# A change to a kernel

A Trainium2 kernel in Tile. Each change is traced through the code before it is run; then its result is given, and at the end why.

## The inputs

From the reference program:

~~~python
D_MODEL = 1024
BATCH = 1
SEQ = 256
DEPTH = 1
D_MIX = D_MODEL
D_CONV = D_MIX // 2
CONV_GROUPS = 8
D_GLA = D_MIX - D_CONV
GLA_HEADS = 4
HEAD_V = D_GLA // GLA_HEADS
HEAD_K = HEAD_V // 2
D_GLA_K = GLA_HEADS * HEAD_K
GATE_RANK = 16
GATE_NORMALIZER = 16.0
CHUNK = 64
D_FF = 2816
CONV_WIDTH = 3
EPS = 1e-6
SPLIT_SIZES = (D_CONV, D_CONV, D_CONV,
               D_GLA_K, D_GLA_K, D_GLA, D_GLA,
               GATE_RANK, GATE_RANK)
D_IN = sum(SPLIT_SIZES)
DEPTH_2 = 2
HEAD_DIM = 64
N_HEADS_TOTAL = D_MODEL // HEAD_DIM
N_HEADS_FOX = N_HEADS_TOTAL // 2
N_HEADS_SB = N_HEADS_TOTAL - N_HEADS_FOX
N_HEADS_SWA = N_HEADS_TOTAL
N_KV_SWA = max(1, N_HEADS_SWA // 8)
WINDOW = 128
Q_BLOCK = 128
ROPE_THETA = 500000.0
ROPE_DIM = HEAD_DIM // 4
D_FF_2 = ((8 * D_MODEL // 3 + 127) // 128) * 128
N_EXPERTS = 8
TOP_K = 2
D_FF_EXPERT = 7 * D_MODEL // 2
D_PLE = 256
LN_EPS = 1e-5
N_EVEN = (DEPTH_2 + 1) // 2
N_ODD = DEPTH_2 // 2
DEEPNORM_ALPHA = (2.0 * DEPTH_2) ** 0.25
def setup_inputs(seed=0):
    out = dict(first_inputs(seed))
    for name, value in second_inputs(seed + 1).items():
        if name != "x":
            out[name + "_2"] = value
    return out
def setup_inputs(seed=0):
    import zlib
    import numpy as np
    out = dict(_drawn_inputs(seed))
    spreads = {}
    factors = {'gate_bias_fwd': 3.655, 'gate_bias_bwd': 3.135, 'c_sinks_2': 7.821, 'router_b_2': 6.476}
    for name, (base, spread) in spreads.items():
        noise = np.random.default_rng([zlib.crc32(name.encode()), seed]).standard_normal(out[name].shape)
        drawn = base * np.exp(spread * noise) if base else spread * noise
        out[name] = jnp.asarray(drawn.astype(out[name].dtype))
    for name, factor in factors.items():
        out[name] = (out[name] * factor).astype(out[name].dtype)
    return out
~~~

## The kernel

This version passes the check below. Parts that the changes do not touch are left out, as marked.

~~~python
from contextlib import ExitStack
import numpy as np
import concourse.bass as bass
import concourse.tile as tile
from concourse import mybir
from concourse._compat import with_exitstack
F32 = mybir.dt.float32
F32R = mybir.dt.float32r
I32 = mybir.dt.int32
AF = mybir.ActivationFunctionType
ALU = mybir.AluOpType
AX = mybir.AxisListType
PSUM = bass.MemoryType.PSUM
P = 128
T = 256
D = 1024
NB = D // P
NFF = 2816 // P
NE = 8
# ... lines 20 to 22 left out
ALPHA = 4.0 ** 0.25
NEG = -1.0e30
GW = 2048
class Cols:
    def __init__(self):
        self.n = 0
        self.at = {}
    def add(self, name, n):
        self.at[name] = (self.n, self.n + n)
        self.n += n
# ... lines 33 to 57 left out
    def put(name, v):
        a, b = CONST.at[name]
        c[:, a:b] = v
# ... lines 61 to 106 left out
def _pack(w, cols, kg=4):
# ... lines 108 to 123 left out
def _pack_inputs(x):
    a = {k: np.asarray(v) for k, v in x.items()}
    s = np.zeros((P, SMALL.n), np.float32)
    def put(name, v):
        lo, hi = SMALL.at[name]
        s[:, lo:hi] = v
# ... lines 130 to 150 left out
    moe_gu = a["moe_w_gate_up_2"][0].reshape(NE, 2, 4, P, 2, 7, 512)
    moe_gu = cu(moe_gu.transpose(0, 5, 1, 4, 3, 2, 6)).reshape(NE * 28, P, GW)
# ... lines 153 to 155 left out
    pp = np.concatenate([_pack(a["ple_w_proj_2"][i], _units(0, 1024, 1024)) for i in range(2)])
    return {
        "xt": cu(a["x"][0].T.reshape(NB, P, T).transpose(1, 0, 2)),
        "x": cu(a["x"][0].reshape(2, P, D)),
        "rep": cu(np.stack([a["norm_mix_post"][0], a["norm_ffn_post"][0], a["ln_mix_g_2"][0], a["ln_mix_b_2"][0],
                            a["ln_ffn_g_2"][0], a["ln_ffn_b_2"][0], a["ln_mix_g_2"][1], a["ln_mix_b_2"][1],
                            a["ln_ffn_g_2"][1], a["ln_ffn_b_2"][1]])),
        "pt": cu(a["p_2"][:, 0].transpose(0, 2, 1).reshape(2, 2, P, T).transpose(0, 2, 1, 3)),
# ... lines 164 to 174 left out
        "c_qkv": _pack(a["c_w_qkv_2"][0], [[(1024, 1280)], [(0, 512)], [(512, 1024)]]),
        "c_out": _pack(a["c_w_out_2"][0], _units(0, 1024)),
        "ple_g": pe, "ple_p": pp,
        "moe_gu": moe_gu, "moe_dn": moe_dn,
    }
DUMP = None
@with_exitstack
# ... lines 182 to 188 stand in the diff
    st = ctx.enter_context(tc.tile_pool(name="st", bufs=2))
    gbctx = tc.tile_pool(name="gb", bufs=1, side="right")
    gbp = gbctx.__enter__()
    tctx = tc.tile_pool(name="tmp", bufs=3, side="right")
    tmp = tctx.__enter__()
    mmp = ctx.enter_context(tc.tile_pool(name="mmp", bufs=4, space=PSUM))
    atp = ctx.enter_context(tc.tile_pool(name="atp", bufs=4, space=PSUM))
    def dump(name, ap):
        if DUMP is not None and name in DUMP:
            nc.gpsimd.dma_start(DUMP[name], ap)
    def bank(name="at"):
        return atp.tile([P, 512], F32, name=name, tag="at")
    X = fix.tile([P, 2, D], F32, name="X")
    gb = gbp.tile([P, 2, D], F32, name="gb")
    ictx = tc.tile_pool(name="inp", bufs=1)
    inp = ictx.__enter__()
    yctx = tc.tile_pool(name="yp", bufs=1, side="right")
    yp = yctx.__enter__()
    xt = yp.tile([P, NB, T], F32, name="xt", tag="y2_h")
    cut = SMALL.at["w_fa"][0]
    small1 = tmp.tile([P, cut], F32, name="small1", bufs=1)
    small2 = fix.tile([P, SMALL.n - cut], F32, name="small2")
    cparts = {}
    def load_const(part, pool):
        a, b = CONST_PARTS[part]
        t = pool.tile([P, b - a], F32, name="cst_" + part)
        nc.scalar.dma_start(t, A["const"][:, a:b])
# ... lines 216 to 220 left out
    def load_gb(i, n, gb=gb):
        nc.sync.dma_start(gb[:, 0:n], A["rep"][i:i + n].unsqueeze(0).to_broadcast([P, n, D]))
# ... lines 223 to 225 left out
    def C(name):
        a, b = CONST.at[name]
        for part, (lo, hi) in CONST_PARTS.items():
            if lo <= a < hi:
                return cparts[part][:, a - lo:b - lo]
    def SM(name, k=None):
        a, b = SMALL.at[name]
        src, o = (small1, 0) if b <= cut else (small2, cut)
        return src[:, a - o:b - o] if k is None else src[:, a - o + k:a - o + k + 1]
    def load_masks(pool, names):
        a, b = MASK.at[names[0]][0], MASK.at[names[-1]][1]
        t = pool.tile([P, b - a], I32, name="msk")
        nc.scalar.dma_start(t, A["mask"][:, a:b])
        return {n: t[:, MASK.at[n][0] - a:MASK.at[n][1] - a] for n in names}
    ident, ones = C("ident"), C("ones")
    queue = [("w_in", g) for g in range(12)] + [("w_out", g) for g in (0, 2, 1, 3)]
    queue += [("w_up", g) for g in range(22)] + [("w_down", g) for g in range(12)]
    queue += [("ab_in", g) for g in range(12)] + [("ab_out", g) for g in (0, 2, 1, 3)]
    queue += [("ffn_gu", g) for g in range(22)] + [("ffn_dn", g) for g in range(12)]
    queue += [("ple_p", 0)] + [("ple_g", g) for g in range(4)]
    queue += [("c_qkv", g) for g in range(5)] + [("c_out", g) for g in (0, 2, 1, 3)]
    moe_queue = []
    for half in range(2):
        blocks = [(e, j) for e in range(4 * half, 4 * half + 4) for j in range(7)]
        for up, down in zip(blocks + [None], [None] + blocks):
            if up is not None:
# ... lines 252 to 270 stand in the diff
            self.stop = len(self.halves)
            self.fine = set()
            self.aside = set()
        def pool_of(self, i):
            if self.turn is None or i < self.turn[0]:
                return 0
            return 1 if (i - self.turn[1]) % (self.pools[0][1] + self.pools[1][1]) < self.pools[1][1] else 0
        def load(self):
            while len(self.raws) < self.cap:
                i = len(self.raws)
# ... lines 281 to 294 stand in the diff
                i, h = self.halves[n]
                self.load()
                hi = hlp.tile([P, GW // 2], F32R, name="wh")
                lo = hlp.tile([P, GW // 2], F32R, name="wl")
                step = GW // 8 if i in self.fine else GW // 2
                for c in range(0, GW // 2, step):
                    raw = self.raws[i][:, h * GW // 2 + c:h * GW // 2 + c + step]
                    S.activation(hi[:, c:c + step], raw, AF.Copy)
                    (nc.gpsimd if n in self.aside else V).tensor_tensor(
                        lo[:, c:c + step], raw, hi[:, c:c + step], op=ALU.subtract)
                self.parts.append((hi, lo))
                if n + 1 == len(self.halves) or self.halves[n + 1][0] != i:
# ... lines 307 to 312 stand in the diff
    class Granule:
        def __init__(self, stream, n):
            self.s, self.n = stream, n
        def get(self, h):
            self.s.split(self.n + h + 1 + AHEAD)
            return self.s.parts[self.n + h]
        def free(self, h):
            assert self.s.done == self.n + h
            self.s.done += 1
    main = Stream(queue, RAW)
    for n, key in enumerate(queue[1:], 1):
        if queue[n - 1][0] != key[0] and queue[n - 1][0] in ("w_out", "w_down", "ab_out", "ffn_dn", "c_out"):
            main.aside |= {main.first[n] + 1, main.first[n] + 3}
        if queue[n - 1][0] == "c_out" and key[0] != "c_out":
            main.aside |= {main.first[n] + i for i in range(4)}
    main.fine |= {0, 1, len(queue) - 6, len(queue) - 5}
    stream = [main]
    def granule(key):
        return stream[0].take(key)
    def mm3(o, lh, ll, rh, rl, start, stop):
        TE.matmul(o, lh, rl, start=start, stop=False)
        TE.matmul(o, lh, rh, start=False, stop=False)
        TE.matmul(o, ll, rh, start=False, stop=stop)
    class Split:
        def __init__(self, pool, n, name, tag=None):
            if isinstance(tag, tuple):
                self.h, self.l = (pool.tile([P, n, T], F32R, name=name, tag=t) for t in tag)
                return
            if tag is not None:
                both = pool.tile([P, n, 2, T], F32R, name=name, tag=tag)
                self.h, self.l = both[:, :, 0], both[:, :, 1]
                return
            self.h = pool.tile([P, n, T], F32R, name=name + "_h")
            self.l = pool.tile([P, n, T], F32R, name=name + "_l")
        def put(self, k, src, n=1, parts=slice(0, P)):
            dst_h, dst_l = self.h[parts, k:k + n], self.l[parts, k:k + n]
            S.activation(dst_h, src, AF.Copy)
            V.tensor_tensor(dst_l, src, dst_h, op=ALU.subtract)
    put_off = []
# ... lines 352 to 360 left out
    def proj(key, kb, a, evac, n=512):
        nm = n // P
        banks = [mmp.tile([P, 2, T], F32, name="mm") for _ in range((nm + 1) // 2)]
# ... lines 364 to 369 left out
        for half in range(0, nk, per):
# ... lines 371 to 386 left out
        for tt in range(2):
# ... lines 388 to 401 left out
    def proj_tok(key, kb, a, evac, u=0, pair=None):
        banks = [mmp.tile([P, 512], F32, name="mm") for _ in range(2)]
# ... lines 404 to 411 left out
    def proj_cross(key, a, evac):
        banks = [None, None]
        for u in range(2):
            banks[u] = [mmp.tile([P, 512], F32, name="mm") for _ in range(2)]
            yield from _tok([(granule(key), banks[u], 0, 4, u)], a, NB, evac)
        yield from _tok([(granule(key), banks[u], 4, 4, u) for u in range(2)], a, NB, evac)
    def run(*gens):
        for g in gens:
            for _ in g:
                pass
# ... lines 422 to 434 left out
    def rsqrt(v, n, which, name, scale=1.0, while_=None):
# ... lines 436 to 438 left out
        S.activation(y, v, AF.Sqrt, scale=4.0 * scale, bias=eps[:, which:which + 1])
# ... lines 440 to 448 left out
        V.scalar_tensor_tensor(y, t, 3.0, y, op0=ALU.add, op1=ALU.mult)
# ... lines 450 to 454 left out
        ps = bank()
# ... lines 456 to 460 left out
    class Sums:
# ... lines 462 to 464 left out
        def add(self, col, src, w):
            for tt in range(2):
                self.n += 1
                TE.matmul(self.ps[:, 2 * col + tt:2 * col + tt + 1], src[:, tt * P:tt * P + P], w,
                          start=(self.n == 1), stop=(self.n == 2 * self.total))
# ... lines 470 to 472 left out
    def sq_of(src, n=1):
# ... lines 474 to 478 left out
    def turn_in(tt, then, halves=(0, 1)):
        for h in halves:
            def turn(h=h):
# ... lines 482 to 492 left out
    def split_in(a, tt, halves=(0, 1)):
        turn_in(tt, split_half(a, tt), halves)
    class PreNorm:
# ... lines 496 to 500 left out
        def put(self, k, src, ts_=slice(0, T)):
            g = SM(self.g, k)
            S.activation(self.a.h[:, k, ts_], src, AF.Copy, scale=g)
            V.scalar_tensor_tensor(self.a.l[:, k, ts_], src, g, self.a.h[:, k, ts_], op0=ALU.mult, op1=ALU.subtract)
# ... lines 505 to 515 left out
        def sums(self):
# ... lines 517 to 527 left out
    def post_rms(row, pool, tag, then):
# ... lines 529 to 532 left out
        def evac(u, tt, ps):
            cs = slice(u * 512, u * 512 + 512)
# ... lines 535 to 537 left out
            if u == 1:
# ... lines 539 to 541 left out
                for q in range(2):
                    cs = slice(q * 512, q * 512 + 512)
# ... lines 544 to 548 left out
        S.activation(dst, src, AF.Copy, scale=w1)
# ... lines 550 to 559 left out
    with tc.tile_pool(name="gla", bufs=1, side="right") as gp, tc.tile_pool(name="gla2", bufs=2, side="right") as gp2:
# ... lines 561 to 574 left out
        V.tensor_tensor(wlr_l, wlr, wlr_h, op=ALU.subtract)
# ... lines 576 to 610 left out
        V.tensor_tensor(R2, R, R, op=ALU.mult)
# ... lines 612 to 614 left out
        for tt in range(2):
            pre = bank()
            TE.matmul(pre, lra[:, tt * P:tt * P + P], gaug, start=True, stop=True)
            t = gp2.tile([P, 512], F32, name="gt", tag="scm")
# ... lines 619 to 694 left out
        def head_out(h, sm_):
# ... lines 696 to 700 left out
            for d in range(2):
                for c in range(4):
# ... lines 703 to 705 left out
                    cs = slice(c * 64, c * 64 + 64)
# ... lines 707 to 724 left out
    with tc.tile_pool(name="mo", bufs=1, side="right") as mo:
# ... lines 726 to 746 left out
    with tc.tile_pool(name="cgv", bufs=2, side="right") as cgp:
        def conv_evac(j):
            got = {}
# ... lines 750 to 761 left out
        first = [mmp.tile([P, 512], F32, name="mm") for _ in range(2)]
# ... lines 763 to 779 left out
        for tt in range(2):
# ... lines 781 to 790 left out
    with tc.tile_pool(name="mo", bufs=1, side="right") as mo:
# ... lines 792 to 797 left out
    class LayerNorm:
        def __init__(self, row, then, gb=gb):
            if row is not None:
                load_gb(row, 2)
            sqrt_soon()
            self.then, self.gb = then, gb
            self.st = st.tile([P, 2, 2, 6], F32, name="ln_st")
        def evac(self, u, tt, ps):
            xs = X[:, tt, u * 512:u * 512 + 512]
            V.scalar_tensor_tensor(xs, xs, ALPHA, ps, op0=ALU.mult, op1=ALU.add)
            self.sums(u, tt)
        def sums(self, u, tt):
            V.bn_stats(self.st[:, tt, u], X[:, tt, u * 512:u * 512 + 512])
            if u == 1:
                self.scale(tt, self.mean(tt))
                self.then(tt)
        def mean(self, tt):
            mv = st.tile([P, 2], F32, name="ln_mv")
            V.bn_aggr(mv, self.st[:, tt])
            return rsqrt(mv[:, 1:2], 1, 1, "ln", while_=lambda: self.centre(tt, mv))
        def centre(self, tt, mv):
            for u in range(2):
                cs = slice(u * 512, u * 512 + 512)
                V.scalar_tensor_tensor(X[:, tt, cs], X[:, tt, cs], mv[:, 0:1], self.gb[:, 0, cs],
                                       op0=ALU.subtract, op1=ALU.mult)
        def scale(self, tt, r):
            for u in range(2):
                cs = slice(u * 512, u * 512 + 512)
                V.scalar_tensor_tensor(X[:, tt, cs], X[:, tt, cs], r, self.gb[:, 1, cs], op0=ALU.mult, op1=ALU.add)
    class Ple:
        def __init__(self, pool, p, pp):
            self.pool, self.p, self.pp = pool, p, pp
        def side(self):
            g = granule("ple_p")
            banks = [[mmp.tile([P, 512], F32, name="mm") for _ in range(2)] for _ in range(2)]
            for k in range(2):
                hi, lo = g.get(k)
                for u in range(2):
                    w = slice(u * 512, u * 512 + 512)
                    for tt in range(2):
                        ts_ = slice(tt * P, tt * P + P)
                        mm3(banks[u][tt], self.p.h[:, k, ts_], self.p.l[:, k, ts_], hi[:, w], lo[:, w],
                            start=(k == 0), stop=(k == 1))
                        if k == 1:
                            S.activation(self.pp[:, tt, w], banks[u][tt], AF.Copy)
                    if u == 1:
                        g.free(k)
                    flush_once()
                    yield
        def gate(self, a, then):
            def evac(u, tt, ps):
                cs = slice(u * 512, u * 512 + 512)
                t = self.pool.tile([P, 512], F32, name="sg", tag="sg", bufs=2)
                S.activation(t, ps, AF.Sigmoid)
                V.tensor_tensor(t, t, self.pp[:, tt, cs], op=ALU.mult)
                V.tensor_tensor(X[:, tt, cs], X[:, tt, cs], t, op=ALU.add)
                then(u, tt)
            for u in range(2):
                yield from proj_tok("ple_g", NB, a, evac, u, pair=0)
# ... lines 857 to 870 left out
    with tc.tile_pool(name="att", bufs=1, side="right") as ap_, tc.tile_pool(name="att2", bufs=3, side="right") as aw:
# ... lines 872 to 894 left out
        V.tensor_tensor(wfa_l, wfa, wfa_h, op=ALU.subtract)
# ... lines 896 to 903 left out
        S.activation(ft, ft, AF.Exp, scale=-1.0)
        S.activation(ft, ft, AF.Ln, bias=1.0)
        V.tensor_scalar(lfT, pf[:8, :T], b_f, 0.0, op0=ALU.add, op1=ALU.min)
        V.tensor_tensor(lfT, lfT, ft, op=ALU.subtract)
# ... lines 908 to 910 left out
        pt = bank()
        for tt in range(2):
# ... lines 913 to 950 left out
        def turned(h, e):
            pt = bank()
# ... lines 953 to 1017 left out
        ln = LayerNorm(2, lambda tt: split_in(a, tt))
# ... lines 1019 to 1032 left out
    with tc.tile_pool(name="cgv", bufs=2, side="right") as cgp:
        u0 = hid.tile([P, 2, T], F32, name="u0")
        def evac_first(u, tt, ps):
            S.activation(u0[:, tt], ps[:, 0:T], AF.Silu)
            V.tensor_tensor(u0[:, tt], u0[:, tt], ps[:, T:], op=ALU.mult)
            if tt == 1:
                def back():
                    pb = atp.tile([P, 2, T], F32, name="ub", tag="at")
# ... lines 1041 to 1044 left out
                put_off.append(back)
        run(proj_tok("ffn_gu", NB, a, evac_first, pair=0))
        for j in range(1, 11):
# ... lines 1048 to 1054 left out
            run(proj("ffn_gu", NB, a, evac))
    with tc.tile_pool(name="ple", bufs=1) as pl:
        pt = pl.tile([P, 2, T], F32, name="pt")
        nc.scalar.dma_start(pt, A["pt"][0])
        pts = Split(pl, 2, "pts")
        pts.put(0, pt, 2)
        ple = Ple(pl, pts, pl.tile([P, 2, D], F32, name="pp"))
        a = Split(inp, NB, "a")
        ln = LayerNorm(4, lambda tt: split_in(a, tt))
# ... lines 1064 to 1069 stand in the diff
        dump("x4", X)
        a2 = Split(hid2, NB, "a2")
        run(ple.gate(a, lambda u, tt: split_in(a2, tt, (u,))))
        flush()
    a = a2
    dump("x5", X)
# ... lines 1076 to 1087 stand in the diff
    onesb = fix.tile([P, P], BF, name="onesb")
    V.tensor_copy(strib, C("stri"))
    V.tensor_copy(onesb, ones)
    with tc.tile_pool(name="swa", bufs=1, side="right") as ap_, tc.tile_pool(name="swa2", bufs=3, side="right") as aw:
        load_const("swa", ap_)
        qT = ap_.tile([P, NB, T], F32, name="qT", tag="qT")
        kT = ap_.tile([P, 2, T], F32, name="kT")
        vT = ap_.tile([P, T], F32, name="vT")
        vt = ap_.tile([P, 2, P], F32, name="vt")
        def rope(dst, n):
            pr = bank()
            TE.matmul(pr[:, :n * T], C("rot"), dst, start=True, stop=True)
            t = aw.tile([P, n, T], F32, name="rt", bufs=1)
            V.tensor_tensor(t, pr[:, :n * T].rearrange("p (n t) -> p n t", n=n),
                            C("sin").unsqueeze(1).to_broadcast([P, n, T]), op=ALU.mult)
            V.tensor_tensor(dst, dst, C("cos").unsqueeze(1).to_broadcast([P, n, T]), op=ALU.mult)
            V.tensor_tensor(dst, dst, t, op=ALU.add)
        def evac_kv(j, ps):
            S.activation(kT[:, 0], ps[:, 0], AF.Copy)
            S.activation(vT, ps[:, 1], AF.Copy)
            def more():
                rope(kT[:, 0:1], 1)
                pv = bank()
                for tt in range(2):
                    TE.transpose(pv[:, tt * P:tt * P + P], vT[:, tt * P:tt * P + P], ident)
                S.activation(vt, pv[:, :T].rearrange("p (a b) -> p a b", a=2), AF.Copy)
                def swap():
                    pk = bank()
# ... lines 1116 to 1138 left out
        def swa_values(h, w):
# ... lines 1140 to 1145 left out
            if r == 1:
                src = po[kv * 64:kv * 64 + 64]
                for i in range(2):
                    o_.put(blk, src[:, i:i + 1], 1, slice(i * 64, i * 64 + 64))
        o_ = Split(hid2, NB, "a2")
        xT = []
        wrg = fix.tile([P, 64], F32, name="wrg")
        wrb = fix.tile([P, 64], F32, name="wrb")
        rg = fix.tile([P, 8], F32, name="rg")
        rb = fix.tile([P, 8], F32, name="rb")
        def router():
            w8 = SM("w_router").rearrange("p (k e) -> p k e", e=8)
            for o, v in ((wrg, "ln_r_g"), (wrb, "ln_r_b")):
                V.tensor_tensor(o.rearrange("p (k e) -> p k e", e=8), w8,
                                SM(v).unsqueeze(2).to_broadcast([P, 8, 8]), op=ALU.mult)
            def sums():
                ps = bank()
                TE.matmul(ps[:, 0:64], ones, wrg, start=True, stop=False)
                TE.matmul(ps[:, 64:128], ones, wrb, start=False, stop=True)
                V.tensor_reduce(rg, ps[:, 0:64].rearrange("p (k e) -> p e k", e=8), axis=AX.X, op=ALU.add)
                V.tensor_reduce(rb, ps[:, 64:128].rearrange("p (k e) -> p e k", e=8), axis=AX.X, op=ALU.add)
                V.tensor_scalar(rg, rg, -1.0, None, op0=ALU.mult)
                V.tensor_tensor(rb, rb, SM("b_router"), op=ALU.add)
            put_off.append(sums)
        router()
        class RoutedNorm(LayerNorm):
            def sums(self, u, tt):
                V.bn_stats(self.st[:, tt, u], X[:, tt, u * 512:u * 512 + 512])
                if not xT:
                    xT.append(ap_.tile([P, NB, T], F32, name="xT", tag="qT"))
                def then(h, ps):
# ... lines 1177 to 1216 stand in the diff
        def fill():
            count[0] += 1
            if count[0] <= 10:
                F.step(1)
                if count[0] == 10:
                    flush()
            elif count[0] > 26 and count[0] <= 34:
                F2.step(1)
        pipelined(16, swa_scores, turned, swa_values, fill)
# ... lines 1226 to 1259 stand in the diff
                V.tensor_scalar(oh, place, n, None, op0=ALU.is_equal)
                V.tensor_tensor(t8, oh, lg, op=ALU.mult)
                V.tensor_reduce(m, t8, axis=AX.X, op=ALU.add)
            V.tensor_tensor(m2, m2, m1, op=ALU.subtract)
            S.activation(m2, m2, AF.Exp)
            V.tensor_scalar(ga, m2, 1.0, None, op0=ALU.add)
            V.reciprocal(ga, ga)
            V.tensor_tensor(m2, m2, ga, op=ALU.mult)
# ... lines 1268 to 1292 stand in the diff
                self.rk, self.e, self.xg = rk, e, xg
                self.cs = slice((e % 2) * P, (e % 2) * P + P)
                self.hts, self.py = [], []
                self.gT = mw.tile([P, T], F32R, name="gT")
                self.gs = mw.tile([P, 1], F32, name="gslot")
            def gates(self):
                e, rk = self.e, self.rk
                gt_ = mw.tile([P, 2, P], F32, name="gtok", bufs=1)
                for tt in range(2):
                    V.tensor_scalar(gt_[:, tt], iota, rk[:, tt, e:e + 1], sel8[:, tt, e:e + 1],
                                    op0=ALU.is_equal, op1=ALU.mult)
                def turn():
                    pt = bank()
                    for tt in range(2):
                        TE.matmul(pt[:, T:T + 1], gt_[:, tt], comb[:, tt, e:e + 1], start=(tt == 0), stop=(tt == 1))
                    pt2 = bank()
                    for tt in range(2):
                        TE.transpose(pt2[:, tt * P:tt * P + P], gt_[:, tt], ident)
                    S.activation(self.gs, pt[:, T:T + 1], AF.Copy)
                    S.activation(self.gT, pt2[:, :T], AF.Copy)
                put_off.append(turn)
            def up(self, j, before=iter(()), soon=False):
                pg = mmp.tile([P, 512], F32, name="mm")
                pu = mmp.tile([P, 512], F32, name="mm")
                for kh in range(2):
                    if kh == 1:
                        run(before)
                    for ps in (pg, pu):
                        g = granule("moe_gu")
                        for half in range(2):
                            hi, lo = g.get(half)
                            for k in range(2):
                                kk, w = 4 * kh + 2 * half + k, slice(k * 512, k * 512 + 512)
                                mm3(ps, self.xg[:, kk, 0, self.cs], self.xg[:, kk, 1, self.cs], hi[:, w], lo[:, w],
                                    start=(kk == 0), stop=(kk == 7))
# ... lines 1328 to 1334 stand in the diff
                    V.tensor_tensor(sg, sg, pu, op=ALU.mult)
                    put_off.append(turn)
                def turn():
                    pt = bank()
                    for q in range(4):
                        TE.transpose(pt[:, q * P:q * P + P], sg[:, q * P:q * P + P], ident)
                    if soon:
                        split(pt)
                    else:
                        put_off.append(lambda: split(pt))
                def split(pt):
                    hh = mh.tile([P, 4, P], F32R, name="hh")
                    hl = mh.tile([P, 4, P], F32R, name="hl_")
                    pv = pt.rearrange("p (a b) -> p a b", a=4)
                    S.activation(hh, pv, AF.Copy)
                    V.tensor_tensor(hl, pv, hh, op=ALU.subtract)
                    self.hts.append((hh, hl))
                if soon:
                    act()
                else:
                    put_off.append(act)
            def down(self, j, after=iter(())):
                if not self.py:
                    self.py = [bank(), bank()]
                for q in range(2):
                    g = granule("moe_dn")
                    for half in range(2):
                        hi, lo = g.get(half)
                        kk = 2 * q + half
                        hh, hl = self.hts[j]
                        for n in range(2):
                            w = slice(n * 512, n * 512 + 512)
                            mm3(self.py[n], hh[:, kk], hl[:, kk], hi[:, w], lo[:, w],
                                start=(j == 0 and kk == 0), stop=(j == 6 and kk == 3))
# ... lines 1369 to 1375 stand in the diff
                    yh = mh.tile([P, 4, P], F32R, name="hh").rearrange("p a b -> p (a b)")
                    yl = mh.tile([P, 4, P], F32R, name="hl_").rearrange("p a b -> p (a b)")
                    S.activation(yh, self.py[n], AF.Copy, scale=self.gs)
                    V.scalar_tensor_tensor(yl, self.py[n], self.gs, yh, op0=ALU.mult, op1=ALU.subtract)
                    ys.append((yh, yl))
                def scatter():
                    for tt in range(2):
                        for u in range(2):
                            ps = bank()
# ... lines 1385 to 1398 stand in the diff
                ex = Expert(rk, e, xg)
                ex.up(0, coming)
                if before is not None:
# ... lines 1402 to 1425 stand in the diff
            stream[0] = Stream(moe_queue, RAW)
            V.tensor_scalar(R8["rank2"], rank, -float(P), None, op0=ALU.add)
            for half in range(2):
                experts(R8["rank2"], half)
                flush()
# ... lines 1431 to 1460 stand in the diff
    from concourse.bass_utils import run_bass_kernel_spmd as _run
    packed = _pack_inputs(inputs)
    nc = _bacc.Bacc("TRN2", target_bir_lowering=False, num_devices=1)
    arrays, A = {}, {}
    for name, a in packed.items():
        a = np.ascontiguousarray(a)
        arrays[f"in_{name}_dram"] = a
        A[name] = nc.dram_tensor(f"in_{name}_dram", a.shape, mybir.dt.from_np(a.dtype), kind="ExternalInput").ap()
    out = nc.dram_tensor("out_0_dram", (2, P, D), F32, kind="ExternalOutput").ap()
    with _tile.TileContext(nc) as tc:
        block_kernel(tc, A, out)
    r = _run(nc, [arrays], core_ids=[0])
    got = r.results[0]["out_0_dram"]
    return np.ascontiguousarray(got).reshape(1, T, D)
~~~

## The check

Each version is built for the chip and then run in the instruction-level simulator with its race detector on. The run must end, and the outputs must be finite and agree with the reference within bounds. A version can fail by a data race, a semaphore race, a deadlock, NaN or inf, wrong values, a read of memory that it has not written, or a refusal by the build. The simulator fills memory that was never written with NaN and refuses most reads of bytes that still belong to an earlier tile. Tile gives a tile its slot at its first write; tiles of one tag take their slots in the order in which the code first writes them, while other ready work may be reordered; a deadlock over slots is found when the kernel is built. The race detector takes semaphore waits and drains, with what follows from them, as order. Queue order serves between TensorE's matmuls and transposes, except in the row-tile case below; on another engine it does not order a compute instruction's write after an earlier compute instruction's read, whatever the distance. It also counts as data races, when nothing orders them, two engines on one PSUM bank and 32-partition quadrant, reads included; two matmuls from different row tiles of one tiling mode into one bank and quadrant; and two Pool instructions in which different Q7 cores both read or both write the same 16 partitions, the cores being counted from each operand's start partition. A wait on an engine's compute instruction covers its earlier compute instructions. Most reads of SBUF or PSUM bytes last written under another tensor's name are refused, padding included.

## Change 1, to the kernel above

~~~diff
--- before.py
+++ after.py
@@ -182,7 +182,7 @@
 def block_kernel(ctx: ExitStack, tc: tile.TileContext, A: dict, out: bass.AP):
     nc = tc.nc
     V, S, TE = nc.vector, nc.scalar, nc.tensor
-    RAW, MORE, HALVES, AHEAD = 5, 8, 4, 3
+    RAW, MORE, HALVES, AHEAD = 5, 9, 4, 3
     fix = ctx.enter_context(tc.tile_pool(name="fix", bufs=1))
     rawp = ctx.enter_context(tc.tile_pool(name="raw", bufs=RAW))
     hlp = ctx.enter_context(tc.tile_pool(name="hl", bufs=HALVES))
@@ -252,19 +252,21 @@
                 moe_queue += [("moe_gu", up[0] * 28 + 4 * up[1] + g) for g in range(4)]
             if down is not None:
                 moe_queue += [("moe_dn", down[0] * 14 + 2 * down[1] + g) for g in range(2)]
-    moe_at = len(queue)
-    queue += moe_queue + [("ple_p", 1)] + [("ple_g", g) for g in range(4, 8)]
+    queue += moe_queue[:6] + [("rep", 6)] + moe_queue[6:]
+    queue += [("rep", 8), ("room", 0), ("ple_p", 1)] + [("ple_g", g) for g in range(4, 8)]
     short = {("w_down", 5), ("w_down", 11), ("ffn_dn", 5), ("ffn_dn", 11)}
     class Stream:
         def __init__(self, queue, depth):
             self.q, self.at, self.raws, self.used = queue, 0, [], {}
             self.halves = []
             for i, kg in enumerate(queue):
-                self.halves += [(i, 0)] if kg in short else [(i, 0), (i, 1)]
+                if kg[0] not in ("rep", "room"):
+                    self.halves += [(i, 0)] if kg in short else [(i, 0), (i, 1)]
             self.first = {}
             for n, (i, h) in enumerate(self.halves):
                 self.first.setdefault(i, n)
             self.parts, self.done, self.whole = [], 0, 0
+            self.hold = len(queue)
             self.pools = [(rawp, depth)]
             self.turn = None
             self.cap = len(queue)
@@ -281,14 +283,20 @@
                 n = self.pool_of(i)
                 pool, bufs = self.pools[n]
                 used = self.used.setdefault(n, [])
-                if len(used) >= bufs and used[-bufs] >= self.whole:
+                if len(used) >= bufs and used[-bufs] >= min(self.whole, self.hold):
                     return
                 used.append(i)
                 raw = pool.tile([P, GW], F32, name="raw")
                 key, g = self.q[i]
                 w = GW // 2 if (key, g) in short else GW
-                nc.sync.dma_start(raw[:, :w], A[key][g][:, :w])
+                if key == "rep":
+                    load_gb(g, 2, raw.rearrange("p (n d) -> p n d", n=2))
+                elif key != "room":
+                    nc.sync.dma_start(raw[:, :w], A[key][g][:, :w])
                 self.raws.append(raw)
+        def other(self, item):
+            self.load()
+            return self.raws[self.q.index(item)].rearrange("p (n d) -> p n d", n=2)
         def split(self, upto):
             while len(self.parts) < min(upto, self.stop) and len(self.parts) - self.done < HALVES:
                 n = len(self.parts)
@@ -307,6 +315,8 @@
                     self.whole = i + 1
                 self.load()
         def take(self, key):
+            while self.q[self.at][0] in ("rep", "room"):
+                self.at += 1
             assert self.q[self.at][0] == key, (self.q[self.at], key)
             self.at += 1
             return Granule(self, self.first[self.at - 1])
@@ -1064,6 +1074,7 @@
         for u in range(2):
             run(proj_tok("ffn_dn", NFF, h_, ln.evac, u, pair=4 if u else None))
         hctx.__exit__(None, None, None)
+        gbctx.__exit__(None, None, None)
         hctx = tc.tile_pool(name="hid2", bufs=1, side="right")
         hid2 = hctx.__enter__()
         run(ple.side())
@@ -1076,12 +1087,15 @@
     ictx.__exit__(None, None, None)
     rawx = ctx.enter_context(tc.tile_pool(name="rawx", bufs=MORE))
     main.pools.append((rawx, MORE))
-    main.turn = (len(main.raws), moe_at + len(moe_queue) // 2)
+    main.turn = (len(main.raws), queue.index(("moe_gu", 4 * 28)))
+    main.hold = queue.index(("rep", 6))
     main.cap = main.turn[1] + MORE
     main.stop = main.first[main.turn[1]]
     load_const("moe", fix)
     R8 = {n: fix.tile([P, 2, 8], F32, name=n) for n in ("lg", "place", "sel8", "comb", "rank", "rank2")}
     lg, place, sel8, comb, rank = (R8[n] for n in ("lg", "place", "sel8", "comb", "rank"))
+    cnt = fix.tile([P, 1], F32, name="cnt")
+    cnti = fix.tile([P, 1], I32, name="cnti")
     BF = mybir.dt.bfloat16
     selb = fix.tile([P, 2, 8], BF, name="selb")
     strib = fix.tile([P, P], BF, name="strib")
@@ -1177,40 +1191,49 @@
                     S.activation(xT[0][:, 4 * h:4 * h + 4, tt * P:tt * P + P], ps, AF.Copy)
                 turn_in(tt, then, (u,))
                 if u == 1:
-                    put_off.append(lambda: put_off.append(lambda: self.logits(tt)))
                     mv = st.tile([P, 2], F32, name="ln_mv")
                     V.bn_aggr(mv, self.st[:, tt])
                     r = rsqrt(mv[:, 1:2], 1, 1, "ln")
-                    self.todo.append((tt, mv, r))
-                    if tt == 0:
-                        put_off.append(lambda: self.centre(0, mv))
-                        put_off.append(lambda: self.scale(0, r))
-            def logits(self, tt):
-                lp = bank()
+                    put_off.append(lambda: put_off.append(lambda: self.logits(tt, mv, r)))
+                    put_off.append(lambda: self.norm(tt, mv, r))
+            def norm(self, tt, mv, r):
+                for u in range(2):
+                    cs = slice(u * 512, u * 512 + 512)
+                    V.tensor_scalar(X[:, tt, cs], X[:, tt, cs], mv[:, 0:1], r, op0=ALU.subtract, op1=ALU.mult)
+            def logits(self, tt, mv, r):
+                lp = mmp.tile([P, 512], F32, name="mm")
                 for k in range(NB):
                     TE.matmul(lp[:, 0:8], xT[0][:, k, tt * P:tt * P + P], wrg[:, k * 8:k * 8 + 8],
                               start=(k == 0), stop=(k == NB - 1))
-                self.lps.append(lp)
-            def route(self):
-                for (tt, mv, r), lp in zip(self.todo, self.lps):
-                    l = lg[:, tt]
-                    V.scalar_tensor_tensor(l, rg, mv[:, 0:1], lp[:, 0:8], op0=ALU.mult, op1=ALU.add)
-                    V.scalar_tensor_tensor(l, l, r, rb, op0=ALU.mult, op1=ALU.add)
-                ge = st.tile([P, 2, 8, 8], F32, name="rt_ge", bufs=1)
-                gt = st.tile([P, 2, 8, 8], F32, name="rt_gt", bufs=1)
-                for tt in range(2):
-                    l = lg[:, tt]
-                    other, own = l.unsqueeze(1).to_broadcast([P, 8, 8]), l.unsqueeze(2).to_broadcast([P, 8, 8])
-                    V.tensor_tensor(ge[:, tt], other, own, op=ALU.is_ge)
-                    V.tensor_tensor(gt[:, tt], other, own, op=ALU.is_gt)
-                before = C("before").rearrange("p (a b) -> p a b", a=8).unsqueeze(1).to_broadcast([P, 2, 8, 8])
-                V.tensor_tensor(ge, ge, before, op=ALU.mult)
+                put_off.append(lambda: self.route(tt, mv, r, lp))
+            def route(self, tt, mv, r, lp):
+                l = lg[:, tt]
+                V.scalar_tensor_tensor(l, rg, mv[:, 0:1], lp[:, 0:8], op0=ALU.mult, op1=ALU.add)
+                V.scalar_tensor_tensor(l, l, r, rb, op0=ALU.mult, op1=ALU.add)
+                ge = st.tile([P, 8, 8], F32, name="rt_ge", bufs=1)
+                gt = st.tile([P, 8, 8], F32, name="rt_gt", bufs=1)
+                other, own = l.unsqueeze(1).to_broadcast([P, 8, 8]), l.unsqueeze(2).to_broadcast([P, 8, 8])
+                V.tensor_tensor(ge, other, own, op=ALU.is_ge)
+                V.tensor_tensor(gt, other, own, op=ALU.is_gt)
+                V.tensor_tensor(ge, ge, C("before").rearrange("p (a b) -> p a b", a=8), op=ALU.mult)
                 V.tensor_tensor(gt, gt, ge, op=ALU.max)
-                V.tensor_reduce(place, gt, axis=AX.X, op=ALU.add)
-                V.tensor_scalar(selb, place, 1.5, None, op0=ALU.is_lt)
-                V.tensor_scalar(sel8, place, 1.5, None, op0=ALU.is_lt)
-        ln = RoutedNorm(6, None)
-        ln.todo, ln.lps = [], []
+                V.tensor_reduce(place[:, tt], gt, axis=AX.X, op=ALU.add)
+                V.tensor_scalar(selb[:, tt], place[:, tt], 1.5, None, op0=ALU.is_lt)
+                V.tensor_scalar(sel8[:, tt], place[:, tt], 1.5, None, op0=ALU.is_lt)
+        def ranks(tt):
+            pk = mmp.tile([P, 512], F32, name="mm")
+            if tt == 0:
+                TE.matmul(pk[:, 0:8], strib, selb[:, 0], start=True, stop=True)
+            else:
+                TE.matmul(pk[:, 0:8], onesb, selb[:, 0], start=True, stop=False)
+                TE.matmul(pk[:, 0:8], strib, selb[:, 1], start=False, stop=False)
+                TE.matmul(pk[:, 8:16], onesb, selb[:, 0], start=False, stop=False)
+                TE.matmul(pk[:, 8:16], onesb, selb[:, 1], start=False, stop=True)
+            V.tensor_copy(rank[:, tt], pk[:, 0:8])
+            if tt == 1:
+                V.tensor_reduce(cnt, pk[:, 8:16], axis=AX.X, op=ALU.max)
+                V.tensor_copy(cnti, cnt)
+        ln = RoutedNorm(None, None)
         F = Fill(proj("c_qkv", NB, a, evac_q(1)))
         count = [0]
         F2 = Fill(proj_cross("c_out", o_, ln.evac))
@@ -1226,34 +1249,12 @@
         F2.drain()
         dump("o2", o_.h)
         flush()
-        ln.route()
-        ln.centre(1, ln.todo[1][1])
-        ln.scale(1, ln.todo[1][2])
     hctx.__exit__(None, None, None)
-    gbctx.__exit__(None, None, None)
-    dump("x6", X)
     with tc.tile_pool(name="moe", bufs=1, side="right") as mp, tc.tile_pool(name="moe2", bufs=2, side="right") as mw, \
             tc.tile_pool(name="moeh", bufs=3, side="right") as mh:
-        XH = mp.tile([P, 2, D], F32R, name="XH")
-        XL = mp.tile([P, 2, D], F32R, name="XL")
-        pk = bank()
-        TE.matmul(pk[:, 0:8], strib, selb[:, 0], start=True, stop=False)
-        TE.matmul(pk[:, 8:16], onesb, selb[:, 0], start=False, stop=False)
-        TE.matmul(pk[:, 8:16], strib, selb[:, 1], start=False, stop=False)
-        TE.matmul(pk[:, 16:24], onesb, selb[:, 0], start=False, stop=False)
-        TE.matmul(pk[:, 16:24], onesb, selb[:, 1], start=False, stop=True)
-        V.tensor_copy(rank, pk[:, 0:16].rearrange("p (t h) -> p t h", t=2))
-        for tt in range(2):
-            for kh in range(2):
-                cs = slice(kh * 512, kh * 512 + 512)
-                S.activation(XH[:, tt, cs], X[:, tt, cs], AF.Copy)
-                (V if kh else nc.gpsimd).tensor_tensor(XL[:, tt, cs], X[:, tt, cs], XH[:, tt, cs], op=ALU.subtract)
+        Y = mp.tile([P, 2, D], F32, name="Y")
         iota = C("iota")
-        cnt = mp.tile([P, 1], F32, name="cnt")
-        cnti = mp.tile([P, 1], I32, name="cnti")
         def gates():
-            V.tensor_reduce(cnt, pk[:, 16:24], axis=AX.X, op=ALU.max)
-            V.tensor_copy(cnti, cnt)
             oh1, oh2, t8 = (mp.tile([P, 2, 8], F32, name=n) for n in ("oh1", "oh2", "t8"))
             m1, m2, ga = (mp.tile([P, 2, 1], F32, name=n) for n in ("m1", "m2", "ga"))
             for oh, m, n in ((oh1, m1, 0.0), (oh2, m2, 1.0)):
@@ -1268,25 +1269,48 @@
             V.tensor_tensor(oh1, oh1, ga.to_broadcast([P, 2, 8]), op=ALU.mult)
             V.tensor_tensor(oh2, oh2, m2.to_broadcast([P, 2, 8]), op=ALU.mult)
             V.tensor_tensor(comb, oh1, oh2, op=ALU.add)
-            nc.gpsimd.tensor_scalar(X, X, ALPHA, None, op0=ALU.mult)
-        def gather(rk, ep):
-            oh = mw.tile([P, 2, 2, P], F32R, name="oh")
-            for i in range(2):
-                for tt in range(2):
+            gain = main.other(("rep", 6))
+            for tt in range(2):
+                nc.gpsimd.tensor_tensor(Y[:, tt], X[:, tt], gain[:, 0], op=ALU.mult)
+                nc.gpsimd.tensor_tensor(Y[:, tt], Y[:, tt], gain[:, 1], op=ALU.add)
+            main.hold = len(queue)
+            touched.clear()
+        touched = {0}
+        def gather(rk, ep, wait=None):
+            oh = mw.tile([P, 2, 2, P], F32, name="oh", bufs=1)
+            xg = mp.tile([P, NB, 2, T], F32R, name="xg", tag="xg")
+            def slots(tt):
+                for i in range(2):
                     e = 2 * ep + i
                     V.tensor_scalar(oh[:, tt, i], iota, rk[:, tt, e:e + 1], sel8[:, tt, e:e + 1],
                                     op0=ALU.is_equal, op1=ALU.mult)
-            xg = mp.tile([P, NB, 2, T], F32R, name="xg", tag="xg")
-            for k in range(NB):
-                ps = atp.tile([P, 2, T], F32, name="xgp", tag="at")
-                for n, src in enumerate((XH, XL)):
-                    for tt in range(2):
-                        TE.matmul(ps[:, n], src[:, tt, k * P:k * P + P], oh[:, tt].rearrange("p a b -> p (a b)"),
-                                  start=(n == 0 and tt == 0), stop=(n == 1 and tt == 1))
-                if k % 2:
-                    V.tensor_copy(xg[:, k], ps)
+            def products(ps, b, tt):
+                for i in range(2):
+                    k = 2 * b + i
+                    TE.matmul(ps[:, i], X[:, tt, k * P:k * P + P], oh[:, tt].rearrange("p a b -> p (a b)"),
+                              start=(tt == 0 and i == 0), stop=(tt == 1 and i == 1))
+            def room():
+                return atp.tile([P, 2, T], F32, name="xgp", tag="at")
+            slots(0)
+            if wait is not None:
+                banks = [room() for _ in range(4)]
+                for b in range(4):
+                    products(banks[b], b, 0)
+                wait()
+            slots(1)
+            for b in range(4):
+                if wait is None:
+                    ps = room()
+                    products(ps, b, 0)
                 else:
-                    S.activation(xg[:, k], ps, AF.Copy)
+                    ps = banks[b]
+                products(ps, b, 1)
+                v = mw.tile([P, 2, T], F32, name="v", tag="sg")
+                for i in range(2):
+                    S.activation(v[:, i], ps[:, i], AF.Identity, scale=SM("ln_r_g", 2 * b + i),
+                                 bias=SM("ln_r_b", 2 * b + i))
+                S.activation(xg[:, 2 * b:2 * b + 2, 0], v, AF.Copy)
+                V.tensor_tensor(xg[:, 2 * b:2 * b + 2, 1], v, xg[:, 2 * b:2 * b + 2, 0], op=ALU.subtract)
                 yield xg
         class Expert:
             def __init__(self, rk, e, xg):
@@ -1328,7 +1352,6 @@
                             g.free(half)
                         flush_once()
                         next(before, None)
-                        next(before, None)
                 sg = mw.tile([P, 512], F32, name="sg")
                 def act():
                     S.activation(sg, pg, AF.Silu)
@@ -1369,7 +1392,6 @@
                         g.free(half)
                     flush_once()
                     next(after, None)
-                    next(after, None)
             def finish(self, last=None):
                 ys = []
                 for n in range(2):
@@ -1385,14 +1407,18 @@
                             cs = slice(u * 512, u * 512 + 512)
                             for n, y in enumerate(ys[u]):
                                 TE.matmul(ps, self.gT[:, tt * P:tt * P + P], y, start=(n == 0), stop=(n == 1))
-                            V.tensor_tensor(X[:, tt, cs], X[:, tt, cs], ps, op=ALU.add)
+                            if not touched:
+                                V.scalar_tensor_tensor(Y[:, tt, cs], Y[:, tt, cs], ALPHA, ps, op0=ALU.mult, op1=ALU.add)
+                            else:
+                                V.tensor_tensor((Y if last is None else X)[:, tt, cs], Y[:, tt, cs], ps, op=ALU.add)
                             if last is not None:
                                 last(u, tt)
+                    touched.add(0)
                 put_off.append(scatter)
-        def experts(rk, half, end=None):
+        def experts(rk, half, wait=None, end=None):
             ep = 2 * half
-            coming = gather(rk, ep)
-            for _ in range(4):
+            coming = gather(rk, ep, wait)
+            for _ in range(2):
                 xg = next(coming)
             before = None
             for e in range(4 * half, 4 * half + 4):
@@ -1402,24 +1428,26 @@
                     before.down(6)
                     before.finish()
                 ex.gates()
+                if e % 4 == 3 and end is not None:
+                    end.load()
                 for j in range(1, 7):
                     ex.up(j, soon=(j == 6 and e % 4 == 3))
                     if j == 6 and e % 4 == 1:
                         coming = gather(rk, ep + 1)
                         got = []
-                        ex.down(5, (got.append(next(coming)) for _ in range(4)))
+                        ex.down(5, (got.append(next(coming)) for _ in range(2)))
                         xg = got[0]
-                    elif j == 6 and e % 4 == 3 and end is not None:
-                        last, after = end()
-                        ex.down(5, after)
-                        run(after)
                     else:
                         ex.down(j - 1)
                 before = ex
-            before.down(6)
-            before.finish(last if end is not None else None)
+            if end is None:
+                before.down(6)
+                before.finish()
+            else:
+                before.down(6, end.split_p())
+                before.finish(end.norm().sums)
         put_off.append(gates)
-        experts(rank, 0)
+        experts(rank, 0, lambda: ranks(1))
         flush()
         most = nc.values_load(cnti[0:1, 0:1], min_val=0, max_val=T)
         with tc.If(most > P):
@@ -1431,30 +1459,32 @@
         stream[0] = main
         main.cap, main.stop = len(queue), len(main.halves)
         main.load()
-        tail = []
-        def end():
-            gb = mp.tile([P, 2, D], F32, name="gb", tag="XH")
-            load_gb(8, 2, gb)
-            pt = mw.tile([P, 2, T], F32, name="pt", tag="sg")
-            nc.gpsimd.dma_start(pt, A["pt"][1])
-            pts = Split(mw, 2, "pts", ("oh", "oh"))
-            tail.append(Ple(mw, pts, mp.tile([P, 2, D], F32, name="pp", tag="XL")))
-            def split_p():
-                pts.put(0, pt, 2)
+        class End:
+            def load(self):
+                self.pt = mw.tile([P, 2, T], F32, name="pt", tag="oh", bufs=1)
+                nc.gpsimd.dma_start(self.pt, A["pt"][1])
+                self.a = None
+            def split_p(self):
+                pts = Split(mw, 2, "pts", ("sg", "sg"))
+                self.ple = Ple(mw, pts, main.other(("room", 0)))
                 yield
-            def split_tail(tt):
-                if len(tail) == 1:
-                    tail.append(Split(mp, NB, "a", "xg"))
-                split_in(tail[1], tt)
-            return LayerNorm(None, split_tail, gb).sums, split_p()
-        experts(rank, 1, end)
+                pts.put(0, self.pt, 2)
+                yield
+            def norm(self):
+                def split(tt):
+                    if self.a is None:
+                        self.a = Split(mp, NB, "a", "xg")
+                    split_in(self.a, tt)
+                return LayerNorm(None, split, main.other(("rep", 8)))
+        end = End()
+        experts(rank, 1, end=end)
         def out_half(u, tt):
             cs = slice(u * 512, u * 512 + 512)
             nc.sync.dma_start(out[tt, :, cs], X[:, tt, cs])
-        run(tail[0].side())
-        while len(tail) == 1:
+        run(end.ple.side())
+        while end.a is None:
             flush_once()
-        run(tail[0].gate(tail[1], out_half))
+        run(end.ple.gate(end.a, out_half))
 def kernel(**inputs):
     import concourse.bacc as _bacc
     import concourse.tile as _tile
~~~

### Trace

1. The diff, hunk by hunk.
- Constants: MORE goes from 8 to 9 (`rawx` slots).
- Queue: `("rep", 6)` enters after six MoE granules; `("rep", 8)` and `("room", 0)` enter before `("ple_p", 1)`. `halves` skips them, and `hold` is added.
- `load`: the reuse test takes `min(self.whole, self.hold)`; a rep item is DMAed by `load_gb` into a raw tile, a room item is not filled. `other` is new.
- `take` skips rep and room items.
- `gbctx` closes before `hid2` opens.
- `main.turn` and `main.hold` are set by index; `cnt` and `cnti` move to `fix`.
- `RoutedNorm`: `norm`, `logits` (bank from `mmp`) and per-tt `route`; a new function `ranks(tt)`; `RoutedNorm(None, None)`.
- After attention: `ln.route()` and both later `ln` calls go, as do `XH`, `XL`, the `pk` matmuls and `V.tensor_copy(rank, ...)`. `Y` is added.
- `gates`: Y = X * gain + bias on Pool. `gather` is rewritten with F32 `oh`, a `wait` hook, two k per bank, and tag `sg` for `v`.
- `up` and `down` lose one `next` each. `scatter` accumulates into Y, with X last. `experts` takes `wait` and an `end` object. `End` replaces `end()`.

2. Queue and raw slots. Do rep and room items break the half indexing? `self.first` is keyed by queue index i, so skipped items have no entry; `take` moves `at` past them before `self.first[self.at - 1]`. The `aside` loop looks up `main.first[n]` only where a w_out, w_down, ab_out, ffn_dn or c_out group ends; the next key after c_out is `moe_gu`, which has halves. No KeyError arises.
Can the rep 6 tile be replaced too early? `whole` becomes i + 1 of a later granule once that is split, which passes rep 6; but `hold` equals rep 6's index until `gates` sets `main.hold = len(queue)`, after its four Pool instructions are issued. A later load into that slot is therefore traced after those reads. With 14 slots in total, the six granules before it and those behind it are loaded before the hold bites, and `gates` is in `put_off`, taken by a `flush_once` in the first `up`. This closes.

3. Rep 8 and room. After the last MoE granule `whole` equals rep 8's index, so both stay protected. When ple_p is split, `whole` passes them, but at most the four `ple_g` granules follow, within 14 slots. The room tile is first written by `S.activation(self.pp[:, tt, w], ...)` in `side`, and read in `gate` afterwards. Its slot is counted in `used`. Nothing fails here on the printed lines.

4. Closing `gb` early. Which reads of `gb` come later? `LayerNorm(4, ...)` issues `centre` and `scale` as `ln.evac` runs, before the exit. `RoutedNorm.norm` uses only `mv` and `r`, and `RoutedNorm(None, None)` skips `load_gb`. The tail norm receives `main.other(("rep", 8))`. The close is sound.

5. Gather banks. `room()` is [P, 2, 256] F32, 2048 bytes, one bank. For b = 0: the tt=0, i=0 matmul has start=True and clears the bits of the whole bank; tt=0, i=1 has start=False and overwrites its own 256 columns; the tt=1 matmuls add in both halves. That is the first idiom in the Trainium skill's PSUM page, with disjoint columns. Four groups stay open in four different `atp` banks. `wait()` calls `ranks(1)`, which takes its bank from `mmp`, so the four held `atp` slots are not needed there. Operands `X` and `oh` are both F32.
`ranks(1)` itself: `pk[:, 0:8]` starts with start=True, `pk[:, 8:16]` follows in the same bank without start, on cleared columns. VectorE then reads one PSUM input per instruction. Legal.

6. Tags. `oh` [P,2,2,128] F32 is 2048 bytes, bufs=1; `End.load` places `pt` [P,2,256] there, after the last gather in code order. `v`, `sg` and the `pts` halves are 2048 bytes each under `sg`. Shapes agree. In `gather`, the first two `next` calls fill k = 0..3, which `up(0)` reads with kh = 0; the `next(before, None)` calls within kh = 0 issue k = 4..7 before kh = 1. Each kh has two `next` calls, enough for the two left.

7. Who writes `rank`, now that `V.tensor_copy(rank, pk[:, 0:16]...)` is removed? The only new writer is `V.tensor_copy(rank[:, tt], pk[:, 0:8])` inside `ranks(tt)`. Its callers: `experts(rank, 0, lambda: ranks(1))` is the one call printed. Could tt = 0 be called elsewhere? `route` ends with `V.tensor_scalar(sel8[:, tt], ...)` and puts nothing off. `logits` puts off only `route`. `norm` issues only `tensor_scalar`. `fill` steps F and F2 and flushes. After `pipelined` come `F2.drain()`, `dump` and `flush()`, then `hctx.__exit__`. The left-out lines are unchanged, and the previous version has no name `ranks`; the name exists only in added lines. So the branch `if tt == 0:` in `ranks` never runs.

8. Could `ranks(1)` supply tt = 0 all the same? With tt = 1 it takes the else branch and copies to `rank[:, 1]`, 8 of the 16 floats per partition. `pk[:, 0:8]` there holds the ranks for token tile 1 only. `rank[:, 0]` gets no value from it. `R8["rank"]` is a fresh `fix` tile; no memset of it is printed.

9. First read. `experts(rank, 0, ...)` calls `gather(rank, 0, wait)`, and the first `next(coming)` runs `slots(0)`:
`V.tensor_scalar(oh[:, tt, i], iota, rk[:, tt, e:e + 1], sel8[:, tt, e:e + 1], ...)` with tt = 0, e = 0. This reads `rank[:, 0, 0:1]` as a pointer scalar. It comes before even `wait()`, so at that point no instruction has written any byte of the `rank` tile. `sel8[:, 0]` was written by `route(0)`, and `iota` comes from the loaded constants; only `rank` lacks a writer.

10. Consequence. The bytes are unwritten, NaN in the simulator, or belong to whatever held that space before. On every schedule the read has no producer. Were it let through, `is_equal` with NaN would select no slot for tile 0 and the output would lose its experts' contribution; the read itself comes first. The tile also has no slot before its first write, so a refusal while building is possible; the printed lines do not show how the builder treats that.

11. Remaining places. `scatter`: `touched` starts as {0} and is cleared in `gates`, which runs in the first `up`, long before the first `finish`; the first scatter scales Y by ALPHA and then adds 0. Last scatter writes X from Y for all four (tt, u) pieces. In the `If` block `rank2` is computed from the whole of `rank`, so it reads the same unwritten half again. In `End`, `split_p` yields once before `put`; `down` calls `next(after)` twice, enough for both steps.

12. Weighing. The queue, `hold`, bank and tag changes close on their own lines. The missing `ranks(0)` is certain on every schedule and is met at the first instruction of the first gather. The forecast is a read of memory that was never written, with a build refusal as the lesser possibility.

Verdict before the run: it reads memory that it has not written, or goes out of bounds (chance of passing: 4 in 100).

### Result

The version read memory that it had not written, or went out of bounds.

~~~text
RuntimeError: Attempt to read data for sbuf tensor rank_6812 (id: 839) accessed memory that's uninitialized
~~~

## Trying a fix

Steps 7 to 9 hold. The uninitialized `rank_6812` is `R8["rank"]`, whose half `rank[:, 0]` `slots(0)` reads although only `ranks(1)` is called. A repair must call `ranks(0)` after `route(0)`; putting it off there keeps tile 0 ahead of `wait`.

~~~diff
--- before.py
+++ after.py
@@ -1221,4 +1221,6 @@
                 V.tensor_scalar(selb[:, tt], place[:, tt], 1.5, None, op0=ALU.is_lt)
                 V.tensor_scalar(sel8[:, tt], place[:, tt], 1.5, None, op0=ALU.is_lt)
+                if tt == 0:
+                    put_off.append(lambda: ranks(0))
         def ranks(tt):
             pk = mmp.tile([P, 512], F32, name="mm")
~~~

The put-off call writes `rank[:, 0]` from `selb[:, 0]` before the first gather, provided that the left-out `flush` empties `put_off`, as `route(1)` needs too. It takes one more `mmp` bank while `c_out` may still hold some; by then three of the four are evacuated, and `lp` is read before `pk` is written. A slot deadlock is therefore unlikely. The larger risk is a later fault in `Y`, `rep` or `End` that the early stop hid. Chance of passing: 84 in 100.

The patched version passed the check.

The run confirms that `rank[:, 0]` lacked a writer and that the later lines pass too; the patched version was not run on a chip. The patch cures the fault and keeps tile 0 ahead of `wait`. "A repair must call `ranks(0)`" is too strict: any instruction that writes tile 0's ranks into that half before `slots(0)` would do. That two `mmp` banks are free by then rests on left-out lines, as the forecast's proviso on `flush` does.

## Why change 1 failed

Most reads need an earlier write to the same bytes; the rule comes from the message and the stated check. Before the change, one `V.tensor_copy(rank, pk[:, 0:16].rearrange("p (t h) -> p t h", t=2))` wrote both halves ahead of the first gather.

By the code a chip would be harmed too: `is_equal` would compare `iota` with leftover bytes, so token tile 0 would get arbitrary slots or none (not run).

The trace in hindsight. Steps 7 to 9 decided it, and they hold.

Step 11 holds: its "then adds 0" is `touched.add(0)`, the marker put in the set, after which the branch taken is `V.tensor_tensor((Y if last is None else X)[:, tt, cs], Y[:, tt, cs], ps, op=ALU.add)`.

The result settles step 10's doubt: the build went through, and the refusal came on reading the data. Step 7's appeal to unchanged left-out lines is supported by the patched version, which adds just that call.

To carry over. When a block that wrote a whole tile is split into a function per index, list the calls for each index value and check that each slice has a writer before its first read, including reads placed ahead of a callback.
